# A change to a kernel

A Trainium2 kernel in Tile for eight cores. Each change is traced through the code before it is run; then its result is given, and at the end why.

## The inputs

From the reference program:

~~~python
D_MODEL = 1024
BATCH = 1
SEQ = 1024
DEPTH = 1
DEC_BATCH = 1
DEC_SEQ = 1024
PAST_LEN = 128
GRID_W = 64
GLA_HEADS = 4
GLA_DK = 64
GLA_DV = 128
GLA_KEY = GLA_HEADS * GLA_DK
GLA_VAL = GLA_HEADS * GLA_DV
GLA_RANK = 16
GLA_TAU = 16.0
GLA_CHUNK = 64
POOL_GROUPS = 4
POOL_GC = 64
POOL_WIDTH = POOL_GROUPS * POOL_GC
POOL_WINDOWS = (2, 4, 8, 16)
NA_HEADS = 4
NA_HD = 64
NA_WIDTH = NA_HEADS * NA_HD
NA_WIN_R = 8
NA_WIN_C = 16
N_BRANCH = 3
D_FF = -(-8 * D_MODEL // (3 * 256)) * 256
DEEPNORM_ALPHA = (2 * DEPTH) ** 0.25
DEEPNORM_BETA = (8 * DEPTH) ** -0.25
LN_EPS = 1e-5
RMS_EPS = 1e-6
IN_SIZES = (GLA_KEY, GLA_KEY, GLA_VAL, GLA_VAL, 2 * GLA_RANK, POOL_WIDTH, 3 * NA_WIDTH, N_BRANCH * D_MODEL)
D_IN = sum(IN_SIZES)
IN_OFFSETS = [int(v) for v in np.cumsum(IN_SIZES)[:-1]]
kernel_name = 'hybrid_gla_pool_natten_encoder'
_first_inputs = setup_float32
_narrow_inputs = setup_float32
~~~

The reference program's inputs, by name, type and shape, before any split over the cores:

~~~text
x_prompt: bfloat16 [1, 1024, 1024]
x_sample: bfloat16 [1, 1024, 1024]
w_in: bfloat16 [1, 1024, 5664]
gla_up_f: bfloat16 [1, 16, 256]
gla_up_b: bfloat16 [1, 16, 256]
gla_bias_f: bfloat16 [1, 256]
gla_bias_b: bfloat16 [1, 256]
gla_norm: bfloat16 [1, 128]
pool_w: bfloat16 [1, 4, 64, 64]
pool_scale: bfloat16 [1, 256]
na_rpb: bfloat16 [1, 4, 15, 31]
w_br_a: bfloat16 [1, 512, 1024]
w_br_b: bfloat16 [1, 256, 1024]
w_br_c: bfloat16 [1, 256, 1024]
w_out: bfloat16 [1, 1024, 1024]
ln1_g: bfloat16 [1, 1024]
ln1_b: bfloat16 [1, 1024]
w_gate: bfloat16 [1, 1024, 2816]
w_up: bfloat16 [1, 1024, 2816]
w_down: bfloat16 [1, 2816, 1024]
ln2_g: bfloat16 [1, 1024]
ln2_b: bfloat16 [1, 1024]
~~~

## The kernel

This version passes the check below. Parts that the changes do not touch are left out, as marked.

~~~python
import numpy as np
import ml_dtypes
import concourse.bass as bass
import concourse.tile as tile
from concourse import mybir
from concourse.libnrt import PhysicalAddress
from concourse.replica_groups import get_dma_mask_from_physical, logical_to_physical_core_id
BF = mybir.dt.bfloat16
F32 = mybir.dt.float32
U8 = mybir.dt.uint8
AF = mybir.ActivationFunctionType
OP = mybir.AluOpType
ALPHA = 2.0 ** 0.25
NEG = -1.0e30
KB = 1024
GROUPS = [list(range(8))]
def input_shard_spec():
    return {}
def _consts():
    ident = np.eye(128, dtype=np.float32)
    m = np.arange(128)[:, None]
    l = np.arange(128)[None, :]
    same = (m // 64) == (l // 64)
    maskf = (same & (m <= l)).astype(np.uint8)
    maskb = (same & (m >= l)).astype(np.uint8)
    band = np.zeros((4, 128, 5, 128), np.float32)
    for gi, w in enumerate((2, 4, 8, 16)):
        full = np.zeros((1024, 1024), np.float32)
        for t in range(1024):
            lo = max(t - w // 2, 0)
            hi = min(t + w - w // 2, 1024)
            full[lo:hi, t] = 1.0 / (hi - lo)
            full[t, t] -= 1.0
        band[gi, :, 0] = full[0:128, 0:128]
        band[gi, :, 1] = full[128:256, 128:256]
        band[gi, :, 2] = full[896:1024, 896:1024]
        band[gi, :, 3] = full[0:128, 128:256]
        band[gi, :, 4] = full[256:384, 128:256]
    colm = np.full((128, 3, 32), NEG, np.float32)
    rowm = np.full((128, 2, 12), NEG, np.float32)
    starts = (0, 8, 24, 32)
    for p in range(128):
        rq, cq = p // 16, p % 16
        for gt, g in enumerate((0, 1, 3)):
            c = 16 * g + cq
            c0 = min(max(c - 8, 0), 48)
            for ck in range(32):
                ca = starts[g] + ck
                if c0 <= ca < c0 + 16:
                    colm[p, gt, ck] = 0.0
        for half in range(2):
            r = rq + 8 * half
            r0 = min(max(r - 4, 0), 8)
            for rk in range(12):
                ra = rk + 4 * half
                if r0 <= ra < r0 + 8:
                    rowm[p, half, rk] = 0.0
    bf = lambda a: np.ascontiguousarray(a).astype(ml_dtypes.bfloat16)
    return bf(ident), maskf, maskb, bf(band.reshape(4, 128, 640)), bf(colm[::-1].reshape(128, 96)), bf(rowm[::-1].reshape(128, 24)), bf(ident[::-1])
def kernel(tc, ins, outs):
    nc = tc.nc
    pe, act, dve, pool_e, sp = nc.tensor, nc.scalar, nc.vector, nc.gpsimd, nc.sync
    pid = nc.partition_id()
    seq = pid // 4
    hd = pid % 4
    c_ident, c_mf, c_mb, c_band, c_col, c_row, c_flip = _consts()
    d_flip = nc.inline_tensor(c_flip, name="c_flip")
    d_ident = nc.inline_tensor(c_ident, name="c_ident")
    d_mf = nc.inline_tensor(c_mf, name="c_mf")
    d_mb = nc.inline_tensor(c_mb, name="c_mb")
    d_band = nc.inline_tensor(c_band, name="c_band")
    d_col = nc.inline_tensor(c_col, name="c_col")
    d_row = nc.inline_tensor(c_row, name="c_row")
    w_in = ins["w_in"]
    with tc.manual_schedule(engines={mybir.EngineType.SP, mybir.EngineType.PE}), tc.sbuf_pool(name="big", bufs=1) as sb, tc.psum_pool(name="ps", bufs=1) as ps, \
            tc.tile_pool(name="dr", bufs=1, space=bass.MemoryType.DRAM) as dr:
        def T(name, shape, dt, off):
            return sb.tile(shape, dt, name=name, offset=off)
        def PM(name):
            return ps.tile([128, 512], F32, name=name, tag="m", bufs=3)
        def PS(name):
            return ps.tile([128, 512], F32, name=name, tag="s", bufs=2)
        def PG(name):
            return ps.tile([128, 512], F32, name=name, tag="g", bufs=3)
        def PMB(name):
            return ps.tile([128, 1024], BF, name=name, tag="m", bufs=3)
        def PSB(name):
            return ps.tile([128, 1024], BF, name=name, tag="s", bufs=2)
        cur = [0]
        def A(name, shape, dt):
            n = int(np.prod(shape[1:])) * (4 if dt == F32 else 2 if dt == BF else 1)
            n = (n + 31) // 32 * 32
            t = T(name, shape, dt, cur[0])
            cur[0] += n
            return t
        ident = A("ident", [128, 128], BF)
        flip = A("flip", [128, 128], BF)
        ones = A("ones", [128, 128], BF)
        maskf = A("maskf", [128, 128], U8)
        maskb = A("maskb", [128, 128], U8)
        band = A("band", [128, 640], BF)
        upw = A("upw", [128, 128], BF)
        gnormb = A("gnormb", [128, 1], BF)
        gnorm = A("gnorm", [128, 1], F32)
        pscb = A("pscb", [128, 1], BF)
        psc = A("psc", [128, 1], F32)
        poolw = A("poolw", [128, 128], BF)
        epsr = A("epsr", [128, 1], F32)
        mhalf = A("mhalf", [128, 1], F32)
        cmb = A("cmb", [128, 128], F32)
        cmd = A("cmd", [128, 128], F32)
        ceps = A("ceps", [128, 2], F32)
        g1c = A("g1c", [128, 8], F32)
        b1c = A("b1c", [128, 8], F32)
        g1cb = A("g1cb", [128, 8], BF)
        b1cb = A("b1cb", [128, 8], BF)
        small = A("small", [128, 128], F32)
        lnbc = A("lnbc", [128, 4, 1024], BF)
        assert cur[0] <= 14 * KB, cur[0]
        OFF_XO = 14 * KB
        OFF_WB = 22 * KB
        OFF_G = 54 * KB
        OFF_C = 102 * KB
        OFF_W = 117 * KB
        x_own = T("x_own", [128, 2, 1024], BF, OFF_XO)
        xoT = T("xoT", [128, 8, 256], BF, OFF_XO + 4 * KB)
        wbra = T("wbra", [128, 4, 1024], BF, OFF_WB)
        wbn = T("wbn", [128, 4, 1024], BF, OFF_WB + 8 * KB)
        wout = T("wout", [128, 8, 1024], BF, OFF_WB + 16 * KB)
        gw = [T(f"gw{j}", [128, 8, 512], BF, OFF_G + j * 8 * KB) for j in range(6)]
        tg = T("tg", [128, 24, 256], BF, OFF_C)
        xs = [T(f"xs{i}", [128, 1024], BF, OFF_W + i * 2 * KB) for i in range(8)]
        xT = T("xT", [128, 8, 1024], BF, OFF_W + 16 * KB)
        wp = T("wp", [128, 8, 704], BF, OFF_W + 32 * KB)
        M0 = OFF_W + 43 * KB
        M1 = M0 + 9 * KB
        rst = T("rst", [128, 1024], BF, M1 + 12 * KB)
        zt = dr.tile([23, 64], BF, name="zt")
        ez = T("ez", [128, 2, 12, 48], BF, M0)
        tb = T("tb", [128, 2, 3, 384], BF, M0 + 3 * KB)
        colm = T("colm", [128, 3, 32], BF, M0 + 8 * KB)
        rowm = T("rowm", [128, 2, 12], BF, M0 + 8 * KB + 256)
        zero = T("zero", [32, 64], BF, M0 + 8 * KB + 512)
        lrT = T("lrT", [128, 1024], BF, OFF_WB + 4 * KB)
        cvt = T("cvt", [128, 2048], BF, OFF_WB)
        dve.memset(cvt[0:64, 0:2], 0.0)
        warm = T("warm", [128, 512], BF, OFF_C + 12 * KB)
        dve.memset(zero[:], 0.0)
        pool_e.dma_start(out=zt[:, :], in_=zero[0:23, :])
        pool_e.dma_start(out=colm[:], in_=d_col[:, :].rearrange("p (g c) -> p g c", g=3))
        pool_e.dma_start(out=rowm[:], in_=d_row[:, :].rearrange("p (g c) -> p g c", g=2))
        pool_e.dma_start(out=zt[4:19, 16:47], in_=ins["na_rpb"][0, bass.ds(hd, 1), :, :].rearrange("a r c -> (a r) c"))
        dve.memset(warm[:], 0.0)
        dve.memset(upw[:], 0.0)
        dve.memset(poolw[:], 0.0)
        act.preload_act_table_set("natural_log_exp_and_others")
        pw0 = PS("pw0")
        for z in range(10):
            pe.matmul(pw0[:], lhsT=warm[:, 0:128], rhs=warm[:], start=True, stop=True)
        dve.memset(lrT[96:128, :], 1.0)
        dve.memset(rst[:], 1.0)
        dve.memset(rst[0:64].rearrange("p (n l) -> p n l", l=64)[:, :, 0:1], 0.0)
        dve.memset(rst[64:128].rearrange("p (n l) -> p n l", l=64)[:, :, 63:64], 0.0)
        col = lambda ap: ap.rearrange("a d -> d a")
        pool_e.memset(mhalf[:], -0.5)
        pool_e.memset(ceps[:, 0:1], 0.0)
        pool_e.memset(ceps[:, 1:2], 1e-5)
        af = T("af", [128, 8, 128], BF, OFF_WB + 28 * KB)
        ab = T("ab", [128, 8, 128], BF, OFF_WB + 30 * KB)
        pool_e.memset(af[:], 0.0)
        pool_e.memset(ab[:], 0.0)
        def ld_wp(dst, base, n):
            src = w_in[0, :, 1536:1568] if base is None else w_in[0, :, bass.ds(hd * n + base, n)]
            sp.dma_start(out=wp[:, :, dst:dst + n], in_=src.rearrange("(k p) c -> p k c", p=128))
        def ld_first(nm):
            for i in range(8):
                if i == 4:
                    ld_wp(320, None, 32)
                    ld_wp(256, 2336, 64)
                sp.dma_start(out=xs[i][:], in_=ins[nm][0, i * 128:(i + 1) * 128, :])
        sp.dma_start(out=ident[:], in_=d_ident[:, :])
        with tc.If(pid < 4) as cmp:
            ld_first("x_prompt")
        with cmp.Else():
            ld_first("x_sample")
        zap = zt[:, :]
        def ld_ez(half, eng):
            for a in range(8):
                src = bass.AP(zap.tensor, zap.offset + (a + (4 if half == 0 else 0)) * 64, [[1, 16], [64, 12], [1, 48]])
                eng.dma_start(out=ez[a * 16:(a + 1) * 16, half], in_=src)
        ld_ez(0, pool_e)
        sp.dma_start(out=upw[64:80, 0:64], in_=ins["gla_up_f"][0, :, bass.ds(hd * 64, 64)])
        sp.dma_start(out=upw[80:96, 64:128], in_=ins["gla_up_b"][0, :, bass.ds(hd * 64, 64)])
        sp.dma_start(out=upw[96:97, 0:64], in_=ins["gla_bias_f"][:, bass.ds(hd * 64, 64)])
        sp.dma_start(out=upw[96:97, 64:128], in_=ins["gla_bias_b"][:, bass.ds(hd * 64, 64)])
        for seg in ((0, 0, 64), (64, 256, 64), (512, 512, 128), (640, 1568, 64), (384, 1824, 64), (448, 2080, 64), (128, 1024, 128)):
            ld_wp(*seg)
        sp.dma_start(out=maskf[:], in_=d_mf[:, :])
        sp.dma_start(out=maskb[:], in_=d_mb[:, :])
        sp.dma_start(out=flip[:], in_=d_flip[:, :])
        sp.dma_start(out=band[:], in_=d_band[bass.ds(hd, 1)].rearrange("a p c -> (a p) c"))
        sp.dma_start(out=poolw[64:128, 0:64], in_=ins["pool_w"][0, bass.ds(hd, 1)].rearrange("a p c -> (a p) c"))
        sp.dma_start(out=pscb[0:64, :], in_=col(ins["pool_scale"][:, bass.ds(hd * 64, 64)]))
        sp.dma_start(out=gnormb[:], in_=col(ins["gla_norm"][:, :]))
        for half in range(2):
            for gt in range(3):
                o = tb[:, half, gt].rearrange("p (r c) -> p r c", c=32)
                pool_e.tensor_tensor(out=o, in0=rowm[:, half].unsqueeze(2).to_broadcast([128, 12, 32]),
                                     in1=colm[:, gt].unsqueeze(1).to_broadcast([128, 12, 32]), op=OP.add)
        dve.memset(ones[:], 1.0 / 128.0)
        dve.memset(epsr[:], 1e-6)
        pool_e.tensor_copy(out=gnorm[:], in_=gnormb[:])
        pool_e.tensor_scalar(out=gnorm[:], in0=gnorm[:], scalar1=64.0, scalar2=None, op0=OP.mult)
        pool_e.tensor_copy(out=psc[0:64, :], in_=pscb[0:64, :])
        own = bass.ds(pid * 128, 128)
        sp.dma_start(out=x_own[:, 0, :], in_=ins["x_prompt"][0, own, :])
        sp.dma_start(out=x_own[:, 1, :], in_=ins["x_sample"][0, own, :])
        for j in range(6):
            if j == 0:
                ld_ez(1, sp)
            sp.dma_start(out=gw[j][:], in_=w_in[0, :, 2592 + 512 * j:2592 + 512 * (j + 1)].rearrange("(k p) c -> p k c", p=128))
        sp.dma_start(out=wbra[:], in_=ins["w_br_a"][0].rearrange("(k p) c -> p k c", p=128))
        sp.dma_start(out=wbn[0:64], in_=ins["w_br_b"][0].rearrange("(k p) c -> p k c", p=64))
        sp.dma_start(out=wbn[64:128], in_=ins["w_br_c"][0].rearrange("(k p) c -> p k c", p=64))
        for j, nm in enumerate(("ln1_g", "ln1_b", "ln2_g", "ln2_b")):
            sp.dma_start(out=lnbc[:, j, :], in_=ins[nm][0, :].partition_broadcast(128))
        sp.dma_start(out=g1cb[:], in_=ins["ln1_g"][0, :].rearrange("(k p) -> p k", p=128), allow_slow_non_contiguous=True)
        sp.dma_start(out=b1cb[:], in_=ins["ln1_b"][0, :].rearrange("(k p) -> p k", p=128), allow_slow_non_contiguous=True)
        sp.dma_start(out=wout[:], in_=ins["w_out"][0].rearrange("(k p) c -> p k c", p=128))
        pool_e.tensor_copy(out=g1c[:], in_=g1cb[:])
        pool_e.tensor_copy(out=b1c[:], in_=b1cb[:])
        for half in range(2):
            for gt, j0 in enumerate((16, 8, 0)):
                o = tb[:, half, gt].rearrange("p (r c) -> p r c", c=32)
                pool_e.tensor_tensor(out=o, in0=ez[:, half, :, j0:j0 + 32], in1=o, op=OP.add)
        qq = T("qq", [128, 1024], BF, OFF_W)
        kk = T("kk", [128, 1024], BF, OFF_W + 2 * KB)
        sgo = T("sgo", [128, 1024], BF, OFF_W + 6 * KB)
        cqk = T("cqk", [128, 2048], BF, OFF_W + 8 * KB)
        vp = T("vp", [128, 8, 192], BF, OFF_W + 12 * KB)
        cqT = cqk[:, 0:1024]
        ckT = cqk[:, 1024:2048]
        cvg = cvt[0:64, :].rearrange("p (g r c) -> p g r c", g=4, r=16)
        vt = vp[:, :, 0:128]
        pin = vp[:, :, 128:192]
        starts = (0, 8, 24, 32)
        def proj(c0, m, n, pp=None, k0=0, k1=8):
            pp = pp or (PG if n else PM)(f"pp{c0}_{n}")
            for k in range(k0, k1):
                pe.matmul(pp[0:m, :], lhsT=wp[:, k, c0:c0 + m], rhs=xT[:, k, n * 512:(n + 1) * 512], start=(k == 0), stop=(k == 7))
            return pp
        hs = [slice(0, 512), slice(512, 1024)]
        la = T("la", [128, 1024], F32, M1)
        t1 = T("t1", [128, 1024], F32, M1 + 4 * KB)
        bcum = T("bcum", [128, 1024], F32, M1 + 8 * KB)
        def x_tr(i):
            o = xT[:, :, i * 128:(i + 1) * 128]
            if i % 4 == 3:
                for hf in range(2):
                    pt = (PSB if hf else PMB)(f"ptx{i}{hf}")
                    for k in range(4):
                        pe.transpose(pt[:, k * 128:(k + 1) * 128], xs[i][:, (hf * 4 + k) * 128:(hf * 4 + k + 1) * 128], ident[:])
                    (act.copy if hf else dve.tensor_copy)(out=o[:, hf * 4:hf * 4 + 4, :], in_=pt[:, 0:512].rearrange("p (k t) -> p k t", k=4))
                return
            pt = PMB(f"ptx{i}")
            for k in range(8):
                pe.transpose(pt[:, k * 128:(k + 1) * 128], xs[i][:, k * 128:(k + 1) * 128], ident[:])
            (act.copy if i % 4 == 1 else dve.tensor_copy)(out=o, in_=pt[:].rearrange("p (k t) -> p k t", k=8))
        def c_ev(n, pp):
            act.copy(out=lrT[0:96, hs[n]], in_=pp[0:96, :])
        def z_chain(n):
            pz = PS(f"pz{n}")
            pe.matmul(pz[:], lhsT=upw[:], rhs=lrT[:, hs[n]], start=True, stop=True)
            act.activation(out=t1[:, hs[n]], in_=pz[:], func=AF.Abs)
            dve.tensor_scalar(out=la[:, hs[n]], in0=pz[:], scalar1=0.0, scalar2=None, op0=OP.min)
            act.activation(out=t1[:, hs[n]], in_=t1[:, hs[n]], func=AF.Exp, scale=-1.0)
            act.activation(out=t1[:, hs[n]], in_=t1[:, hs[n]], func=AF.Ln, bias=1.0)
            dve.tensor_tensor(out=la[:, hs[n]], in0=la[:, hs[n]], in1=t1[:, hs[n]], op=OP.subtract)
            dve.tensor_tensor_scan(out=bcum[0:64, hs[n]], data0=rst[0:64, hs[n]], data1=la[0:64, hs[n]], initial=0.0, op0=OP.mult, op1=OP.add)
            rv_ = slice(n * 512 + 511, n * 512 - 1 if n else None, -1)
            dve.tensor_tensor_scan(out=bcum[64:128, rv_], data0=rst[64:128, rv_], data1=la[64:128, rv_], initial=0.0, op0=OP.mult, op1=OP.add)
        def a_ev(n, pp):
            act.activation(out=qq[0:64, hs[n]], in_=pp[0:64, :], func=AF.Copy, scale=0.125)
            dve.tensor_copy(out=kk[0:64, hs[n]], in_=pp[64:128, :])
            act.copy(out=qq[64:128, hs[n]], in_=qq[0:64, hs[n]])
            dve.tensor_copy(out=kk[64:128, hs[n]], in_=kk[0:64, hs[n]])
# ... lines 287 to 298 left out
        for i in range(8):
            pv = (PG if i % 2 else PM)(f"pv{i}")
            for k in range(8):
                pe.matmul(pv[:, 0:192], lhsT=xT[:, k, i * 128:(i + 1) * 128], rhs=wp[:, k, 512:704], start=(k == 0), stop=(k == 7))
            act.copy(out=vp[:, i, :], in_=pv[:, 0:192])
        ep = T("ep", [128, 1024], BF, M1 + 4 * KB)
# ... lines 305 to 310 left out
        b3 = bcum[:].rearrange("p (n l) -> p n l", l=64)
        act.activation(out=dec[0:64], in_=b3[0:64, :, 63:64].rearrange("p n l -> p (n l)"), func=AF.Exp, scale=1.0 / 16)
        act.activation(out=dec[64:128], in_=b3[64:128, :, 0:1].rearrange("p n l -> p (n l)"), func=AF.Exp, scale=1.0 / 16)
        for n in range(2):
            act.activation(out=em[:, hs[n]], in_=bcum[:, hs[n]], func=AF.Exp, scale=-1.0 / 16)
            dve.tensor_tensor(out=kk[:, hs[n]], in0=kk[:, hs[n]], in1=em[:, hs[n]], op=OP.mult)
            dve.tensor_tensor(out=kend[:, hs[n]].rearrange("p (n l) -> p n l", l=64), in0=kk[:, hs[n]].rearrange("p (n l) -> p n l", l=64),
                              in1=dec[:, n * 8:n * 8 + 8].unsqueeze(2).to_broadcast([128, 8, 64]), op=OP.mult)
            act.activation(out=ep[:, hs[n]], in_=bcum[:, hs[n]], func=AF.Exp, scale=1.0 / 16)
            dve.tensor_tensor(out=qq[:, hs[n]], in0=qq[:, hs[n]], in1=ep[:, hs[n]], op=OP.mult)
        dve.tensor_copy(out=d0[0:64, :], in_=dec[0:64, :])
# ... lines 322 to 325 left out
        def g_pk():
            pk = PMB("pk")
            for i in range(8):
                pe.transpose(pk[:, i * 128:(i + 1) * 128], kend[:, i * 128:(i + 1) * 128], ident[:])
            for n in (0, 1):
                (dve.tensor_copy if n else act.copy)(out=ket[:, n * 4:n * 4 + 4].rearrange("p a b -> p (a b)"), in_=pk[:, hs[n]])
        def g_pd(q):
            pds = [PM(f"pd{q}{par}") for par in range(2)]
            top = 8 if q == 0 else 7
            for par in range(2):
                for jj in range(par, top, 2):
                    m = q * 8 + jj
                    for rows, n in ((slice(0, 64), m), (slice(64, 128), 15 - m)):
                        kr = slice(64 * (n % 2), 64 * (n % 2) + 64)
                        pe.matmul(pds[par][rows, jj // 2 * 128:jj // 2 * 128 + 128], lhsT=ket[kr, n // 2, rows], rhs=vt[kr, n // 2, :], start=True, stop=True)
            for jj in range(top):
                m = q * 8 + jj
                src = pds[jj % 2][:, jj // 2 * 128:jj // 2 * 128 + 128]
                if m == 0:
                    dve.tensor_copy(out=st[:, 1, :], in_=src)
                else:
                    dve.scalar_tensor_tensor(out=st[:, m + 1, :], in0=st[:, m, :], scalar=d0[:, m:m + 1], in1=src, op0=OP.mult, op1=OP.add)
                if m % 4 == 3 or m == 14:
                    a, b = m // 4 * 4 + 1, m + 2
                    act.copy(out=sst[0:64, a:b, :], in_=st[0:64, a:b, :])
                    pool_e.tensor_copy(out=sst[64:128, 16 - b:16 - a, :], in_=st[64:128, b - 1:a - 1:-1, :])
        def d_proj(n):
            pp = proj(384, 128, n)
            act.activation(out=cqT[:, hs[n]].rearrange("p (g r c) -> p g r c", g=4, r=8), in_=pp[:].rearrange("p (r g c) -> p g r c", r=8, g=4), func=AF.Copy, scale=0.125)
            dve.tensor_copy(out=ckT[0:64, hs[n]], in_=pp[64:128, :])
        def x_oT():
            for b in range(2):
                pt = ps.tile([128, 1024], BF, name=f"pto{b}", tag="g", bufs=3)
                for k in range(8):
                    pe.transpose(pt[:, k * 128:(k + 1) * 128], x_own[:, b, k * 128:(k + 1) * 128], ident[:])
                (act.copy if b else dve.tensor_copy)(out=xoT[:, :, b * 128:(b + 1) * 128], in_=pt[:].rearrange("p (k t) -> p k t", k=8))
        tgo = T("tgo", [128, 1024], BF, OFF_C + 12 * KB)
        def og_proj(n):
            pp = proj(128, 128, n)
            act.activation(out=tgo[:, hs[n]], in_=pp[:], func=AF.Tanh, scale=0.5)
            dve.scalar_tensor_tensor(out=sgo[:, hs[n]], in0=tgo[:, hs[n]], scalar=1.0, in1=pp[:], op0=OP.add, op1=OP.mult)
        def g_pf(q4):
            pf = PS(f"pf{q4}")
            pb = PS(f"pb{q4}")
            for jj in range(4):
                i = q4 * 4 + jj
                ts_ = slice(i * 128, (i + 1) * 128)
                pe.matmul(pf[:, jj * 128:(jj + 1) * 128], lhsT=kk[0:64, ts_], rhs=qq[0:64, ts_], start=True, stop=True)
                pe.matmul(pb[:, jj * 128:(jj + 1) * 128], lhsT=kk[64:128, ts_], rhs=qq[64:128, ts_], start=True, stop=True)
            dve.copy_predicated(out=af[:, q4 * 4:q4 * 4 + 4, :], mask=maskf[:].unsqueeze(1).to_broadcast([128, 4, 128]),
                                data=pf[:].rearrange("p (a b) -> p a b", a=4))
            dve.copy_predicated(out=ab[:, q4 * 4:q4 * 4 + 4, :], mask=maskb[:].unsqueeze(1).to_broadcast([128, 4, 128]),
                                data=pb[:].rearrange("p (a b) -> p a b", a=4))
            for t in (af[:, q4 * 4:q4 * 4 + 4, :],):
                pool_e.tensor_tensor(out=t, in0=t, in1=ab[:, q4 * 4:q4 * 4 + 4, :], op=OP.add)
        packa = T("packa", [128, 8, 128], BF, OFF_W + 86 * KB)
        packb = T("packb", [128, 8, 128], BF, OFF_W + 88 * KB)
        rs = T("rs", [128, 1024], F32, M1 + 15 * KB)
        dg = T("dg", [128, 8, 128], BF, M1 + 8 * KB)
        osq = T("osq", [128, 1024], BF, M1 + 19 * KB)
        prs, pos = {}, {}
        def g_po(q4):
            p = PM(f"po{q4}")
            for jj in range(4):
                i = q4 * 4 + jj
                sl = slice(jj * 128, (jj + 1) * 128)
                pe.matmul(p[:, sl], lhsT=vt[:, i, :], rhs=af[:, i, :], start=True, stop=False)
                for c in range(2):
                    n = 2 * i + c
                    pe.matmul(p[:, jj * 128 + c * 64:jj * 128 + (c + 1) * 64], lhsT=sst[:, n, :],
                              rhs=qq[:, n * 64:(n + 1) * 64], start=False, stop=(c == 1))
            act.activation(out=osq[:, hs[q4]], in_=p[:], func=AF.Square)
            pos[q4] = p
        def g_pr():
            pr = PM("pr")
            for i in range(8):
                pe.matmul(pr[:, i:i + 1], lhsT=osq[:, i * 128:(i + 1) * 128], rhs=ones[:, 0:1], start=True, stop=True)
            msq = small[:, 64:72]
            act.activation(out=msq, in_=pr[:, 0:8], func=AF.Identity, bias=epsr[:])
            pool_e.tensor_tensor(out=msq, in0=msq, in1=mhalf[:].to_broadcast([128, 8]), op=OP.pow)
            for i in range(8):
                if i % 2:
                    act.activation(out=dg[:, i, :], in_=ident[:], func=AF.Copy, scale=small[:, 64 + i:65 + i])
                else:
                    dve.tensor_scalar(out=dg[:, i, :], in0=ident[:], scalar1=small[:, 64 + i:65 + i], scalar2=None, op0=OP.mult)
            prs[0] = prs[1] = pr
        def g_out(q4):
            pr, p = prs[q4], pos[q4]
            pe.matmul(pr[:], lhsT=ones[:], rhs=dg[:, q4 * 4:q4 * 4 + 4, :].rearrange("p a b -> p (a b)"), start=True, stop=True)
            dve.scalar_tensor_tensor(out=rs[:, hs[q4]], in0=pr[:], scalar=gnorm[:], in1=sgo[:, hs[q4]], op0=OP.mult, op1=OP.mult)
            dve.tensor_tensor(out=packa[:, q4 * 4:q4 * 4 + 4, :], in0=p[:].rearrange("p (a b) -> p a b", a=4),
                              in1=rs[:, hs[q4]].rearrange("p (a b) -> p a b", a=4), op=OP.mult)
        gst = [0, None]
        def fill(cnt):
            for _ in range(cnt):
                i = gst[0]
                if i == 192:
                    return
                cb2, r = i // 16, i % 16
                cb, k = cb2 * 2 + r // 8, r % 8
                if r == 0:
                    gst[1] = PG(f"pg{cb2}")
                pg = gst[1]
                pe.matmul(pg[:, r // 8 * 256:(r // 8 + 1) * 256], lhsT=gw[cb // 4][:, k, (cb % 4) * 128:(cb % 4 + 1) * 128],
                          rhs=xoT[:, k, :], start=(k == 0), stop=(k == 7))
                if r == 15:
                    act.activation(out=tg[:, cb2 * 2:cb2 * 2 + 2, :].rearrange("p a b -> p (a b)"), in_=pg[:], func=AF.Tanh, scale=0.5)
                gst[0] += 1
        vn = T("vn", [128, 17 * 64], BF, M1 + 12 * KB - 128)
        nmx = T("nmx", [128, 32], F32, M1 + 14 * KB + 128)
        pr_ = [T(f"P{z}", [128, 384], BF, M1 + 4 * KB + z * 768) for z in range(4)]
        prT = [T(f"PT{z}", [128, 3, 128], BF, o_) for z, o_ in enumerate((M1 + 7 * KB, M1 + 10 * KB, M1 + 10 * KB + 768, OFF_W + 40 * KB))]
        ck3 = ckT.rearrange("p (r c) -> p r c", c=64)
        S_ = {}
        def n_v():
            pvn = PSB("pvn")
            ck3 = ckT.rearrange("p (r c) -> p r c", c=64)
            for g in range(4):
                for rg in range(4):
                    pe.transpose(pvn[:, (g * 4 + rg) * 64:(g * 4 + rg + 1) * 64],
                                 cvg[:, g, rg * 4:rg * 4 + 4, :].rearrange("p a b -> p (a b)"), ident[0:64, 0:64])
            act.copy(out=vn[:, 64:], in_=pvn[:])
            pool_e.memset(vn[:, 0:64], 0.0)
        def n_s(z):
            half, g = z // 4, z % 4
            gt = (0, 1, 1, 2)[g]
            S = PS(f"S{z}")
            rk0 = 4 * half
            pe.matmul(S[:, 0:384], lhsT=flip[:], rhs=tb[:, half, gt, :], start=True, stop=False)
            pe.matmul(S[:, 0:384], lhsT=cqT[:, z * 128:(z + 1) * 128],
                      rhs=ck3[:, rk0:rk0 + 12, starts[g]:starts[g] + 32], start=False, stop=True)
            mx = nmx[:, z * 2:z * 2 + 1]
            sm = nmx[:, z * 2 + 1:z * 2 + 2]
            dve.tensor_reduce(out=mx, in_=S[:, 0:384], axis=mybir.AxisListType.X, op=OP.max, negate=True)
            P = pr_[z % 4]
            PT = prT[z % 4]
            act.activation(out=P[:], in_=S[:, 0:384], func=AF.Exp, bias=mx, accum_out=sm)
            dve.reciprocal(out=sm, in_=sm)
            dve.tensor_scalar(out=P[:], in0=P[:], scalar1=sm, scalar2=None, op0=OP.mult)
            S_[z] = (S, P, PT)
        def n_t(z):
            S, P, PT = S_[z]
            ptp = S[:].bitcast(BF)
            for c in range(3):
                pe.transpose(ptp[:, c * 128:(c + 1) * 128], P[:, c * 128:(c + 1) * 128], ident[:])
            dve.tensor_copy(out=PT[:].rearrange("p a b -> p (a b)"), in_=ptp[:, 0:384])
        def n_o(z):
            half, g = z // 4, z % 4
            S, P, PT = S_[z]
            for c in range(3):
                pe.matmul(S[:, 384:512], lhsT=vn[:, (g * 4 + half + c) * 64:(g * 4 + half + c + 2) * 64], rhs=PT[:, c, :],
                          start=(c == 0), stop=(c == 2))
            o = packb[64:128, half * 4:half * 4 + 4, :].rearrange("p a (r c) -> p (a r) c", r=2)[:, :, g * 16:g * 16 + 16]
            act.copy(out=o, in_=S[64:128, 384:512].rearrange("p (r c) -> p r c", r=8))
        pmT = T("pmT", [128, 1024], BF, M0)
        def p_q(q4):
            pq = PM(f"pq{q4}")
            for jj in range(4):
                i = q4 * 4 + jj
                srcs = [(i, 0 if i == 0 else 2 if i == 7 else 1)]
                if i > 0:
                    srcs.append((i - 1, 3))
                if i < 7:
                    srcs.append((i + 1, 4))
                for z, (ii, bm) in enumerate(srcs):
                    pe.matmul(pq[:, jj * 128:(jj + 1) * 128], lhsT=vp[:, ii, 64:192], rhs=band[:, bm * 128:(bm + 1) * 128],
                              start=(z == 0), stop=(z == len(srcs) - 1))
            act.copy(out=pmT[:, hs[q4]], in_=pq[:])
        def p_w(q4):
            pw = PM(f"pw{q4}")
            pe.matmul(pw[:], lhsT=poolw[:], rhs=pmT[:, hs[q4]], start=True, stop=True)
            act.activation(out=packb[0:64, q4 * 4:q4 * 4 + 4, :], in_=pw[0:64, :].rearrange("p (a b) -> p a b", a=4),
                           func=AF.Identity, scale=psc[0:64, :])
        lr3 = lrT[0:64, :].rearrange("p (r c) -> p r c", c=64)
        for g in range(4):
            pool_e.tensor_copy(out=cvg[:, g], in_=lr3[:, :, starts[g]:starts[g] + 32])
        d_proj(0)
        g_pk()
        g_pf(0)
        x_oT()
        og_proj(0)
        g_pf(1)
        g_pd(0)
        og_proj(1)
        n_v()
        d_proj(1)
        g_pd(1)
        fill(8)
        n_s(0)
        n_s(1)
        fill(20)
        n_t(0)
        n_t(1)
        g_po(0)
        fill(4)
        g_po(1)
        n_o(0)
        n_o(1)
        fill(6)
        g_pr()
        n_s(2)
        n_s(3)
        fill(28)
        n_t(2)
        n_t(3)
        g_out(0)
        fill(9)
        g_out(1)
        n_o(2)
        n_o(3)
        p_q(0)
        fill(2)
        n_s(4)
        n_s(5)
        p_q(1)
        p_w(0)
        fill(14)
        p_w(1)
        n_t(4)
        n_t(5)
        fill(9)
        n_o(4)
        n_o(5)
        fill(6)
        n_s(6)
        n_s(7)
        fill(24)
        n_t(6)
        n_t(7)
        fill(9)
        n_o(6)
        n_o(7)
        recva = T("recva", [128, 8, 128], BF, OFF_W + 82 * KB)
        recvb = T("recvb", [128, 8, 128], BF, OFF_W + 84 * KB)
        for (rc, pk_) in ((recva, packa), (recvb, packb)):
            with tc.collective(replica_groups=GROUPS, shared_outs=[rc[:]], sems=1) as cc:
                (rsem,) = cc.sems
                inc = cc.remote_dma_broadcast_einops(rc[:], pk_[:], remote_sem=rsem, rearrange="R P S F -> S P R F")
                cc.wait_inc(rsem, inc, acquire=[rc[:]])
        fill(192)
        wd = []
        for c in range(6):
            wd.append(T(f"wd{c}", [128, 4 if c < 5 else 2, 1024], BF, OFF_G + c * 8 * KB))
        def ld_wd(c):
            n = 4 if c < 5 else 2
            sp.dma_start(out=wd[c][:], in_=ins["w_down"][0, c * 512:c * 512 + n * 128, :].rearrange("(k p) c -> p k c", p=128))
        def ld_gu(c):
            n = 512 if c < 5 else 256
            for (t_, nm) in ((wg[c], "w_gate"), (wu[c], "w_up")):
                sp.dma_start(out=t_[:], in_=ins[nm][0, :, c * 512:c * 512 + n].rearrange("(k p) c -> p k c", p=128))
        for c in range(3):
            ld_wd(c)
        fence = dr.tile([1, 64], BF, name="fence")
        sp.dma_start(out=fence[0:1, 0:32], in_=recva[0:1, 0, 0:32])
        sp.dma_start(out=fence[0:1, 32:64], in_=recvb[0:1, 0, 0:32])
        mT = T("mT", [128, 8, 256], BF, OFF_W + 78 * KB)
        um = [T(f"um{z}", [128, 512], BF, OFF_W + 74 * KB + z * KB) for z in range(4)]
        rva = recva[:].rearrange("p (s h) t -> p h s t", s=2)
        rvb = recvb[:].rearrange("p (s h) t -> p h s t", s=2)
        bps = {}
        def br_a(d2):
            pa = bps[d2, 0] = (PG if d2 % 2 else PM)(f"pa{d2}")
            for u in range(2):
                dsl = slice((d2 * 2 + u) * 128, (d2 * 2 + u + 1) * 128)
                for h in range(4):
                    pe.matmul(pa[:, u * 256:(u + 1) * 256], lhsT=wbra[:, h, dsl], rhs=rva[:, h], start=(h == 0), stop=(h == 3))
        def br_bc(d2):
            PX = PG if d2 % 2 else PM
            pb_, pc = bps[d2, 1], bps[d2, 2] = PX(f"pbb{d2}"), PX(f"pc{d2}")
            for u in range(2):
                dsl = slice((d2 * 2 + u) * 128, (d2 * 2 + u + 1) * 128)
                for h in range(4):
                    pe.matmul(pb_[:, u * 256:(u + 1) * 256], lhsT=wbn[0:64, h, dsl], rhs=rvb[0:64, h], start=(h == 0), stop=(h == 3))
                    pe.matmul(pc[:, u * 256:(u + 1) * 256], lhsT=wbn[64:128, h, dsl], rhs=rvb[64:128, h], start=(h == 0), stop=(h == 3))
        def br_ev(d2, order, e1, e2):
            md = mT[:, d2 * 2:d2 * 2 + 2, :].rearrange("p a b -> p (a b)")
            us = [um[(d2 % 2) * 2][:], um[(d2 % 2) * 2 + 1][:], md]
            for z, br in enumerate(order):
                tgs = tg[:, br * 8 + d2 * 2:br * 8 + d2 * 2 + 2, :].rearrange("p a b -> p (a b)")
                dve.scalar_tensor_tensor(out=us[z], in0=tgs, scalar=1.0, in1=bps[d2, br][:], op0=OP.add, op1=OP.mult)
                if z == 1:
                    e1.tensor_tensor(out=us[0], in0=us[0], in1=us[1], op=OP.add)
            e2.tensor_tensor(out=md, in0=us[0], in1=md, op=OP.add)
        br_a(0)
        br_bc(0)
# ... lines 611 to 620 left out
        wg, wu = [], []
        off = OFF_W
        for c in range(6):
            n = 512 if c < 5 else 256
            wg.append(T(f"wg{c}", [128, 8, n], BF, off))
            wu.append(T(f"wu{c}", [128, 8, n], BF, off + n * 16))
# ... lines 627 to 636 left out
        def ln_stats(tin, base, eps):
            for n in range(2):
                dve.bn_stats(out=mv[:, base + n * 6:base + n * 6 + 6], in_=tin[:, n * 512:(n + 1) * 512])
            dve.bn_aggr(out=mv[:, base + 12:base + 14], in_=mv[:, base:base + 12])
            epi.append(dve.tensor_scalar(out=mv[:, base + 14:base + 15], in0=mv[:, base + 13:base + 14], scalar1=eps, scalar2=None, op0=OP.add))
            pows.append(pool_e.tensor_tensor(out=mv[:, base + 15:base + 16], in0=mv[:, base + 14:base + 15], in1=mhalf[:], op=OP.pow))
            return mv[:, base + 12:base + 13], mv[:, base + 15:base + 16]
        tln = [T(f"tln{b}", [128, 1024], F32, OFF_WB + 24 * KB + b * 4 * KB) for b in range(1)]
        tlB = [T(f"tlB{j}", [128, 512], F32, OFF_WB + 28 * KB + j * 2 * KB) for j in range(2)]
        x1 = [T(f"x1_{b}", [128, 1024], F32, OFF_WB + 16 * KB + b * 4 * KB) for b in range(1)]
        x1B = [T(f"x1B{j}", [128, 512], F32, OFF_WB + 20 * KB + j * 2 * KB) for j in range(2)]
        xhB = [T(f"xhB{j}", [128, 512], BF, OFF_W + 88 * KB + j * KB) for j in range(2)]
        lnB = T("lnB", [128, 4, 512], BF, OFF_G + 44 * KB)
        tl0 = [T(f"tl0_{b}", [128, 1024], F32, OFF_W + 66 * KB + b * 4 * KB) for b in range(2)]
        xev = []
        def mk_x1T(b):
            for hf in range(2):
                px = PSB(f"px{b}{hf}")
                for kk_ in range(4):
                    k = hf * 4 + kk_
                    pe.transpose(px[:, kk_ * 128:(kk_ + 1) * 128], xh[b][:, k * 128:(k + 1) * 128], ident[:])
                for kk_ in range(4):
                    k = hf * 4 + kk_
                    src = px[:, kk_ * 128:(kk_ + 1) * 128]
                    if hf:
                        act.activation(out=x1T[b][:, k, :], in_=src, func=AF.Identity, scale=g1c[:, k:k + 1], bias=b1c[:, k:k + 1])
                    else:
                        xev.append(dve.tensor_scalar(out=x1T[b][:, k, :], in0=src, scalar1=g1c[:, k:k + 1], scalar2=b1c[:, k:k + 1], op0=OP.mult, op1=OP.add))
        pws = {}
        for b in range(2):
            for n in range(2):
                pws[b, n] = (PG if b and n == 0 else PM)(f"pwo{b}{n}")
            for ks in (range(6), range(6, 8)):
                for n in range(2):
                    for k in ks:
                        pe.matmul(pws[b, n][:], lhsT=mT[:, k, b * 128:(b + 1) * 128], rhs=wout[:, k, n * 512:(n + 1) * 512], start=(k == 0), stop=(k == 7))
        def ln1(b):
            for n in range(2):
                pw = pws[b, n]
                dve.scalar_tensor_tensor(out=tl0[b][:, n * 512:(n + 1) * 512], in0=x_own[:, b, n * 512:(n + 1) * 512], scalar=2 * ALPHA, in1=pw[:], op0=OP.mult, op1=OP.add)
            mu, rstd = ln_stats(tl0[b], b * 16, 4e-5)
            dve.tensor_scalar(out=xh[b][:], in0=tl0[b][:], scalar1=mu, scalar2=rstd, op0=OP.subtract, op1=OP.mult)
        ln1(0)
        mk_x1T(0)
        with tc.issue_after(xev[3].ins):
            ln1(1)
        for c in range(6):
# ... lines 684 to 689 left out
        for j, nm in enumerate(("ln1_g", "ln1_b", "ln2_g", "ln2_b")):
            for h in range(2):
                sp.dma_start(out=lnB[64 * h:64 * h + 64, j, :], in_=ins[nm][0, h * 512:(h + 1) * 512].partition_broadcast(64))
        with tc.issue_after(pows[1].ins):
            for t, op in ((cmb, OP.add), (cmd, OP.subtract)):
# ... lines 695 to 712 left out
                def gu(gi, u, ks):
                    us = slice(u * 128, (u + 1) * 128)
                    f = grp[gi][0] + u
                    fs = slice(f % 4 * 128, f % 4 * 128 + 128)
                    for pp, ww in zip(pgs[gi], (wg[f4], wu[f4])):
                        for k in ks:
                            pe.matmul(pp[:, us], lhsT=ww[:, k, fs], rhs=x1T[b][:, k, :], start=(k == 0), stop=(k == 7))
# ... lines 720 to 749 left out
                def ln2(n):
                    cs = slice(n * 512, (n + 1) * 512)
                    dve.scalar_tensor_tensor(out=tln[0][:, cs], in0=tln[0][:, cs], scalar=mu, in1=lnbc[:, 2, cs], op0=OP.subtract, op1=OP.mult)
                    return dve.scalar_tensor_tensor(out=yb[0][:, cs], in0=tln[0][:, cs], scalar=rstd, in1=lnbc[:, 3, cs], op0=OP.mult, op1=OP.add)
# ... lines 754 to 765 left out
        WZ = ((0, 384), (384, 128))
# ... lines 767 to 829 left out
~~~

## The check

Each version is built for the chip and then run in the instruction-level simulator with its race detector on. The run must end, and the outputs must be finite and agree with the reference within bounds. A version can fail by a data race, a semaphore race, a deadlock, NaN or inf, wrong values, a read of memory that it has not written, or a refusal by the build. The simulator fills memory that was never written with NaN and refuses most reads of bytes that still belong to an earlier tile. Tile gives a tile its slot at its first write; tiles of one tag take their slots in the order in which the code first writes them, while other ready work may be reordered; a deadlock over slots is found when the kernel is built.

## Change 1, to the kernel above

~~~diff
--- before.py
+++ after.py
@@ -56,15 +56,14 @@
                 if r0 <= ra < r0 + 8:
                     rowm[p, half, rk] = 0.0
     bf = lambda a: np.ascontiguousarray(a).astype(ml_dtypes.bfloat16)
-    return bf(ident), maskf, maskb, bf(band.reshape(4, 128, 640)), bf(colm[::-1].reshape(128, 96)), bf(rowm[::-1].reshape(128, 24)), bf(ident[::-1])
+    return bf(ident), maskf, maskb, bf(band.reshape(4, 128, 640)), bf(colm.reshape(128, 96)), bf(rowm.reshape(128, 24))
 def kernel(tc, ins, outs):
     nc = tc.nc
     pe, act, dve, pool_e, sp = nc.tensor, nc.scalar, nc.vector, nc.gpsimd, nc.sync
     pid = nc.partition_id()
     seq = pid // 4
     hd = pid % 4
-    c_ident, c_mf, c_mb, c_band, c_col, c_row, c_flip = _consts()
-    d_flip = nc.inline_tensor(c_flip, name="c_flip")
+    c_ident, c_mf, c_mb, c_band, c_col, c_row = _consts()
     d_ident = nc.inline_tensor(c_ident, name="c_ident")
     d_mf = nc.inline_tensor(c_mf, name="c_mf")
     d_mb = nc.inline_tensor(c_mb, name="c_mb")
@@ -94,7 +93,6 @@
             cur[0] += n
             return t
         ident = A("ident", [128, 128], BF)
-        flip = A("flip", [128, 128], BF)
         ones = A("ones", [128, 128], BF)
         maskf = A("maskf", [128, 128], U8)
         maskb = A("maskb", [128, 128], U8)
@@ -153,9 +151,8 @@
         dve.memset(warm[:], 0.0)
         dve.memset(upw[:], 0.0)
         dve.memset(poolw[:], 0.0)
-        act.preload_act_table_set("natural_log_exp_and_others")
         pw0 = PS("pw0")
-        for z in range(10):
+        for z in range(9):
             pe.matmul(pw0[:], lhsT=warm[:, 0:128], rhs=warm[:], start=True, stop=True)
         dve.memset(lrT[96:128, :], 1.0)
         dve.memset(rst[:], 1.0)
@@ -175,10 +172,11 @@
         def ld_first(nm):
             for i in range(8):
                 if i == 4:
-                    ld_wp(320, None, 32)
                     ld_wp(256, 2336, 64)
                 sp.dma_start(out=xs[i][:], in_=ins[nm][0, i * 128:(i + 1) * 128, :])
-        sp.dma_start(out=ident[:], in_=d_ident[:, :])
+        act.dma_start(out=ident[:], in_=d_ident[:, :])
+        act.dma_start(out=wp[:, :, 320:352], in_=w_in[0, :, 1536:1568].rearrange("(k p) c -> p k c", p=128))
+        act.preload_act_table_set("natural_log_exp_and_others")
         with tc.If(pid < 4) as cmp:
             ld_first("x_prompt")
         with cmp.Else():
@@ -186,7 +184,7 @@
         zap = zt[:, :]
         def ld_ez(half, eng):
             for a in range(8):
-                src = bass.AP(zap.tensor, zap.offset + (a + (4 if half == 0 else 0)) * 64, [[1, 16], [64, 12], [1, 48]])
+                src = bass.AP(zap.tensor, zap.offset + (7 - a + (4 if half == 0 else 0)) * 64 + 15, [[-1, 16], [64, 12], [1, 48]])
                 eng.dma_start(out=ez[a * 16:(a + 1) * 16, half], in_=src)
         ld_ez(0, pool_e)
         sp.dma_start(out=upw[64:80, 0:64], in_=ins["gla_up_f"][0, :, bass.ds(hd * 64, 64)])
@@ -197,7 +195,6 @@
             ld_wp(*seg)
         sp.dma_start(out=maskf[:], in_=d_mf[:, :])
         sp.dma_start(out=maskb[:], in_=d_mb[:, :])
-        sp.dma_start(out=flip[:], in_=d_flip[:, :])
         sp.dma_start(out=band[:], in_=d_band[bass.ds(hd, 1)].rearrange("a p c -> (a p) c"))
         sp.dma_start(out=poolw[64:128, 0:64], in_=ins["pool_w"][0, bass.ds(hd, 1)].rearrange("a p c -> (a p) c"))
         sp.dma_start(out=pscb[0:64, :], in_=col(ins["pool_scale"][:, bass.ds(hd * 64, 64)]))
@@ -436,6 +433,7 @@
         pr_ = [T(f"P{z}", [128, 384], BF, M1 + 4 * KB + z * 768) for z in range(4)]
         prT = [T(f"PT{z}", [128, 3, 128], BF, o_) for z, o_ in enumerate((M1 + 7 * KB, M1 + 10 * KB, M1 + 10 * KB + 768, OFF_W + 40 * KB))]
         ck3 = ckT.rearrange("p (r c) -> p r c", c=64)
+        sneg = [T(f"sneg{z}", [128, 384], F32, OFF_W + 32 * KB + z * 1536) for z in range(4)]
         S_ = {}
         def n_v():
             pvn = PSB("pvn")
@@ -451,15 +449,15 @@
             gt = (0, 1, 1, 2)[g]
             S = PS(f"S{z}")
             rk0 = 4 * half
-            pe.matmul(S[:, 0:384], lhsT=flip[:], rhs=tb[:, half, gt, :], start=True, stop=False)
             pe.matmul(S[:, 0:384], lhsT=cqT[:, z * 128:(z + 1) * 128],
-                      rhs=ck3[:, rk0:rk0 + 12, starts[g]:starts[g] + 32], start=False, stop=True)
+                      rhs=ck3[:, rk0:rk0 + 12, starts[g]:starts[g] + 32], start=True, stop=True)
             mx = nmx[:, z * 2:z * 2 + 1]
             sm = nmx[:, z * 2 + 1:z * 2 + 2]
-            dve.tensor_reduce(out=mx, in_=S[:, 0:384], axis=mybir.AxisListType.X, op=OP.max, negate=True)
+            sb_ = sneg[z % 4]
+            dve.tensor_tensor_reduce(out=sb_[:], in0=S[:, 0:384], in1=tb[:, half, gt, :], scale=-1.0, scalar=3.0e38, op0=OP.add, op1=OP.min, accum_out=mx)
             P = pr_[z % 4]
             PT = prT[z % 4]
-            act.activation(out=P[:], in_=S[:, 0:384], func=AF.Exp, bias=mx, accum_out=sm)
+            act.activation(out=P[:], in_=sb_[:], func=AF.Exp, bias=mx, scale=-1.0, accum_out=sm)
             dve.reciprocal(out=sm, in_=sm)
             dve.tensor_scalar(out=P[:], in0=P[:], scalar1=sm, scalar2=None, op0=OP.mult)
             S_[z] = (S, P, PT)
@@ -525,7 +523,7 @@
         g_pr()
         n_s(2)
         n_s(3)
-        fill(28)
+        fill(34)
         n_t(2)
         n_t(3)
         g_out(0)
~~~

### Trace

1. Hunks in order.
- `_consts` returns `colm` and `rowm` unreversed and drops `ident[::-1]`; `d_flip`, the tile `flip` and its load go.
- The `pw0` loop runs 9 times, not 10 (tag "s").
- `ident` and `wp[:, :, 320:352]` are now loaded from `act`, and the table preload follows them; `ld_first` loses `ld_wp(320, None, 32)`.
- `ld_ez` reads `zt` from row `7 - a`, column 15, with step -1.
- Four F32 tiles `sneg` appear at `OFF_W + 32 * KB`.
- `n_s` has one matmul, a `tensor_tensor_reduce` and an Exp reading `sneg`.
- One `fill(28)` becomes `fill(34)`.

2. Does the bias still meet the right query? Before, `lhsT=flip[:]` gave S row p the row 127-p of `tb`. For p = 16·rq+cq, that is a = 7-rq, j = 15-cq, so the value came from `zt` offset (7-rq+off)·64 + 15-cq. The new source at partition a·16+j is (7-a+off)·64 + 15 - j, the same number for the same query. For p=0: 7·64+15 both ways. For p=37 (a=2, j=5): 5·64+10 both ways. For p=127: 0 both ways. `colm` and `rowm` are indexed by p directly, so dropping `[::-1]` matches. The column windows `j0` in `(16, 8, 0)` are untouched.

3. Does the reversed source leave `zt`? `zt` has 23·64 = 1472 elements. The largest start is (7+4)·64+15 = 719; adding 11·64 and 47 gives 1470. The smallest is 0+15-15 = 0. All inside. Columns 0 to 62 are read; the zero DMA writes all 64 columns of 23 rows, and `na_rpb` fills 4:19, 16:47. Both writers precede `ld_ez` in the text on the same DRAM tile. Even a range taken only forward from column 15 overlaps both writes, so the dependency does not rest on the exact span.

4. Is the negative step itself acceptable? It sits on a DRAM source's outer dimension; the innermost run is still 48 contiguous elements. The destination is 16 consecutive partitions through dim 0. The Trainium skill does not say that a DMA source may step backwards, nor that it may not. This remains a residual doubt, not a finding.

5. Do the moved loads still precede their readers? `ident` is first used by `x_tr`'s `pe.transpose`; the `act.dma_start(out=ident[:]...)` is its only writer and textually earlier. The low-rank projection needs columns 256 to 351: 256:320 still come from `ld_wp(256, 2336, 64)`, and 320:352 from the ACT DMA with the same source columns 1536:1568. The Trainium skill's DMA page has DMAs from ACT as HWDGE, and no cast or accumulate is involved. Semaphores are generated by tile access, whatever queue issues. Nothing else wrote that slice. The preload still precedes every printed activation. One fewer warm-up matmul changes nothing that is read, since `pw0` is never evacuated.

6. What lives under `sneg`? Each tile is 384·4 = 1536 B; four cover `OFF_W` + 32 KB to +38 KB. `wp` is 8·704·2 = 11264 B, +32 KB to +43 KB, so they overlap. Is `wp` still read when `sneg0` is first written? Its printed readers are `proj`, in `og_proj` (128:256) and `d_proj` (384:512), and the `pv` loop (512:704). PE is in manual order: `og_proj(1)`, `n_v()`, `d_proj(1)`, `g_pd(1)`, `fill(8)`, `n_s(0)`. The last `wp` read, `d_proj(1)`, is ahead of `n_s(0)`. The first `sneg` write waits for the release of `wp`, which depends on all its accessors, and none of those depends on `n_s`. There is no cycle.

7. Other neighbours: `prT[3]` starts at +40 KB, past +38 KB. `xT` ends at +32 KB; `M0` begins at +43 KB. `wg`/`wu` later start at `OFF_W`; with 8 KB per full tile the third chunk falls on this range. Part of that code is left out (627 to 636), but the tiles are created after all `n_s`, and `n_s(7)`'s Exp does not need any gate weight. Offsets of `kend`, `st` and others (305 to 310) and of `sst` (322 to 325) are not printed; no guess is made.

8. Arithmetic in `n_s`. With scale -1 applied to the add, `sb_` = -(S + tb). The min over it, started at 3.0e38, is -max, stored in `mx`. Masked entries reach about +2e30 in `sb_`, below 3.0e38 and finite in fp32. Then Exp computes exp(-1·`sb_` + `mx`) = exp(S + tb - max), at most 1, with masked entries 0. This equals the former `negate=True` result. Each query has 8·16 unmasked keys, so the sum is at least 1 and the reciprocal is finite. The Trainium skill does not spell out the operand order of this instruction; the names read consistently this way.

9. Operand rules: a VectorE instruction may take at most one tensor input from PSUM, as the Trainium skill's PSUM page states. `in0` is PSUM, `in1` is `tb` in SBUF, and outputs are F32 in SBUF. No SBUF pair of inputs exists, so the quadrant hang does not arise. `accum_out=mx` is a [128,1] F32 slice.

10. PSUM S: the single matmul now has `start=True, stop=True`, covering columns 0:384 entirely, so no stale data joins. Previously Exp read S before `n_t` overwrote it; now only the reduce reads S. The transposes into `ptp` need P, which follows Exp, which follows the reduce. Thus the overwrite stays ordered.

11. Reuse: `sneg[z % 4]` is rewritten at z=4 after Exp at z=0 read it; this is a tracked write after read, like `pr_[z % 4]`. The `nmx` columns are distinct for every z.

12. Does `fill(34)` break an index? Before it 8+20+4+4... needs correcting: the calls are 8, 20, 4, 6, hence 38, and 72 afterwards. At i=71, cb2=4, r=7, cb=8, so `gw[2]`, legitimately loaded. The stretch totals 145 rather than 139, below 192; `fill(192)` stops at `if i == 192`. Only `pg` tiles use tag "g" here, each evacuated by its Tanh.

13. Space: `flip` removed frees 256 B below the 14 KB assertion; `sneg` adds no new range.

14. Weighing: no fault was found. The riskiest new access is `sneg` over `wp`, closed by `d_proj(1)` standing before `n_s(0)` on the manually ordered PE. Remaining doubts are the backward DMA step and the builder's acceptance and reading of `tensor_tensor_reduce`. The version is expected to pass.

Verdict before the run: it passes the check (chance of passing: 77 in 100).

### Result

The version was refused by the build.

~~~text
ValueError: I-217: neuron-cc cannot compile the DMA traced at kernel.py:188. Its source access pattern on zt_156 is [[-1, 16], [64, 12], [1, 48]] ([step, count] in elements, after Bass reshaped it to match the other side), starting at element 719. Dim 0 has a step of -1, and only a later dim may step backwards through DRAM. Issue one DMA for each step of dim 0, or copy in forward order and reorder afterwards (a matmul with a flipped identity reverses the partitions of finite values).
~~~

## Trying a fix

The message refuses the DMA in `ld_ez`: the source on `zt` is [[-1, 16], [64, 12], [1, 48]] from element 719. That is half 0, a = 0: (7 + 4)·64 + 15. The changed `src` line put -1 on dim 0, which feeds the 16 partitions; all sixteen DMAs, both halves, share it. This repair is to keep row 16·a+j reading `zt` column 15-j+c with a forward dim 0. Mirroring the columns once, zr[x] = zt[62-x], turns that column into j+(47-c). So `ld_ez` can read forward from column j, `ez` holds c mirrored, and the add into `tb` reads it backwards. The table is only 15 by 31, so it is mirrored on chip before `zt` is filled; no DMA steps backwards and `flip` stays removed.

~~~diff
--- before.py
+++ after.py
@@ -140,4 +140,5 @@
         rowm = T("rowm", [128, 2, 12], BF, M0 + 8 * KB + 256)
         zero = T("zero", [32, 64], BF, M0 + 8 * KB + 512)
+        rpbs = T("rpbs", [16, 2, 32], BF, M0 + 8 * KB + 640)
         lrT = T("lrT", [128, 1024], BF, OFF_WB + 4 * KB)
         cvt = T("cvt", [128, 2048], BF, OFF_WB)
@@ -148,5 +149,7 @@
         pool_e.dma_start(out=colm[:], in_=d_col[:, :].rearrange("p (g c) -> p g c", g=3))
         pool_e.dma_start(out=rowm[:], in_=d_row[:, :].rearrange("p (g c) -> p g c", g=2))
-        pool_e.dma_start(out=zt[4:19, 16:47], in_=ins["na_rpb"][0, bass.ds(hd, 1), :, :].rearrange("a r c -> (a r) c"))
+        pool_e.dma_start(out=rpbs[0:15, 0, 0:31], in_=ins["na_rpb"][0, bass.ds(hd, 1), :, :].rearrange("a r c -> (a r) c"))
+        dve.tensor_copy(out=rpbs[0:15, 1, 0:31], in_=rpbs[0:15, 0, 30::-1])
+        pool_e.dma_start(out=zt[4:19, 16:47], in_=rpbs[0:15, 1, 0:31])
         dve.memset(warm[:], 0.0)
         dve.memset(upw[:], 0.0)
@@ -185,5 +188,5 @@
         def ld_ez(half, eng):
             for a in range(8):
-                src = bass.AP(zap.tensor, zap.offset + (7 - a + (4 if half == 0 else 0)) * 64 + 15, [[-1, 16], [64, 12], [1, 48]])
+                src = bass.AP(zap.tensor, zap.offset + (7 - a + (4 if half == 0 else 0)) * 64, [[1, 16], [64, 12], [1, 48]])
                 eng.dma_start(out=ez[a * 16:(a + 1) * 16, half], in_=src)
         ld_ez(0, pool_e)
@@ -230,5 +233,5 @@
             for gt, j0 in enumerate((16, 8, 0)):
                 o = tb[:, half, gt].rearrange("p (r c) -> p r c", c=32)
-                pool_e.tensor_tensor(out=o, in0=ez[:, half, :, j0:j0 + 32], in1=o, op=OP.add)
+                pool_e.tensor_tensor(out=o, in0=ez[:, half, :, slice(47 - j0, 15 - j0 if j0 < 16 else None, -1)], in1=o, op=OP.add)
         qq = T("qq", [128, 1024], BF, OFF_W)
         kk = T("kk", [128, 1024], BF, OFF_W + 2 * KB)
~~~

Every `ld_ez` source now has the forward pattern of the passing kernel and ends at element 704+15+704+47 = 1470 of 1472. The mirrored slices run 31 to 0, 39 to 8 and 47 to 16, each 32 long. The table stays in columns 16:47, since 62-16 = 46 and 62-46 = 16. `rpbs` takes 128 B, ending at `M0` + 8 KB + 768, below `M1`. The main remaining risk is `tensor_tensor_reduce`, which the first refusal may have hidden. Chance of passing: 77 in 100.

The patched version passed the check.

The run confirms that the forward source builds and that the mirrored values give outputs within bounds; the patched version was not run on a chip. The patch cures the fault and keeps the change, `flip` staying removed. It gives up the direct fill of `zt`: the table now waits for one more DMA and a copy. "Every `ld_ez` source ... ends at element ... 1470" is false: only half 0 with a = 0 ends there.

## Why change 1 failed

The deciding rule comes from the build's message: through DRAM only a later dim may step backwards, never dim 0. Before the change the source was `[[1, 16], [64, 12], [1, 48]]`, and the matmul with `lhsT=flip[:]` reversed the partitions afterwards. That forward step was what protected these lines; removing `flip` moved the reversal into dim 0 of the DMA.

On a chip. The build refuses this version, so no program exists and nothing reaches a chip.

The trace in hindsight. Step 4 reached the right place and let it go. It noted that the negative step "sits on a DRAM source's outer dimension" and left "a residual doubt, not a finding"; the forecast then leaned on a pass.

The printed code showed the risk: the pattern is hand-built with `bass.AP`, and the replaced form stepped forwards in dim 0 and paid for a `flip` load and a matmul to get the reversal.

Steps 2 and 3 hold: the reversed source names the right values, from 0 up to 1470, inside 1472 elements. That question could not settle whether the DMA compiles. The fill counts 38, 72 and 145 recount correctly. The patched version keeps `sneg` and `tensor_tensor_reduce` and passes, which agrees with steps 6 and 8 in the simulator. The choice of `sneg` over `wp` as the riskiest access, in step 14, was wrong.

To carry over. When a change folds a reversal into a DMA, find which dim of the DRAM pattern carries the negative step: by this build's message dim 0 must not step backwards, while a later dim may.
